# A change to a kernel

A Trainium2 kernel in raw Bass. Each change is traced through the code before it is run; then its result is given, and at the end why.

## The inputs

From the reference program:

~~~python
D_MODEL = 2048
BATCH = 1
SEQ = 256
DEPTH = 1
CTX_LEN = 256
GRID_W = 64
N_DIR = 2
D_MIX = D_MODEL
SSD_WIDTH = D_MIX // 2
GDN_WIDTH = D_MIX - SSD_WIDTH
SSD_HEAD_DIM = 64
SSD_HEADS = SSD_WIDTH // SSD_HEAD_DIM
SSD_GROUPS = 2
SSD_HEADS_PER_GROUP = SSD_HEADS // SSD_GROUPS
SSD_STATE = 128
SSD_CONV_DIM = SSD_WIDTH + 2 * SSD_GROUPS * SSD_STATE
GDN_HEAD_DIM = 128
GDN_HEADS = GDN_WIDTH // GDN_HEAD_DIM
GDN_CONV_DIM = 3 * GDN_WIDTH
CONV_K = 5
CHUNK = 128
EPS = 1e-6
OFF_XBC = D_MIX
OFF_DT = OFF_XBC + SSD_CONV_DIM
OFF_QKV = OFF_DT + N_DIR * SSD_HEADS
OFF_BETA = OFF_QKV + GDN_CONV_DIM
OFF_ALPHA = OFF_BETA + N_DIR * GDN_HEADS
IN_DIM = OFF_ALPHA + N_DIR * GDN_HEADS
DEPTH_2 = 2
ATTN_WIDTH = D_MODEL // 2
CONV_WIDTH = D_MODEL - ATTN_WIDTH
N_HEADS = 8
HEAD_DV = ATTN_WIDTH // N_HEADS
HEAD_DK = HEAD_DV // 2
N_CONV_GROUPS = 8
CONV_K_2 = 3
D_FF = 4 * D_MODEL
NUM_BUCKETS = 32
MAX_DISTANCE = 128
MAX_EXACT = NUM_BUCKETS // 2
Q_BLOCK = 128
NEG = -1e30
def setup_inputs(seed=0):
    out = dict(first_inputs(seed))
    for name, value in second_inputs(seed + 1).items():
        if name != "x":
            out[name + "_2"] = value
    return out
def setup_inputs(seed=0):
    import zlib
    import numpy as np
    out = dict(_drawn_inputs(seed))
    spreads = {}
    factors = {'conv_ssd_b': 4.064,
     'ssd_d': 2.739,
     'gdn_norm_w': 3.864,
     'q_norm_g_2': 7.083,
     'k_norm_g_2': 5.802,
     'lambda_q1_2': 2.673,
     'subln_g_2': 4.763}
    for name, (base, spread) in spreads.items():
        noise = np.random.default_rng([zlib.crc32(name.encode()), seed]).standard_normal(out[name].shape)
        drawn = base * np.exp(spread * noise) if base else spread * noise
        out[name] = jnp.asarray(drawn.astype(out[name].dtype))
    for name, factor in factors.items():
        out[name] = (out[name] * factor).astype(out[name].dtype)
    return out
~~~

## The kernel

This version passes the check below. Parts that the changes do not touch are left out, as marked.

~~~python
import math
import numpy as np
import concourse.bass as bass
from concourse import mybir
from contextlib import ExitStack
F32 = mybir.dt.float32
F32R = mybir.dt.float32r
ACT = mybir.ActivationFunctionType
ALU = mybir.AluOpType
AX = mybir.AxisListType
ds = bass.ds
P = 128
D = 2048
KT = D // P
L = 256
T = 512
C = T // P
ROW = 64
HG = 8
# ... lines 20 to 23 left out
BIG = 1e30
LEVELS = 7
PACKED = 5
B32 = 32
HEADS = 8
DK = 64
BUCKETS = 32
LAYERS = 2
LOG_EXP = "natural_log_exp_and_others"
FQ = 4
N_GATE = 16
U_ADA = 0
U_SMALL = 48 - N_GATE
U_GDN = U_SMALL + 1
U_BC = U_GDN + 4 * HG
U_SSD = U_BC + 4
U_WOUT = U_SSD + 2 * TS
U_LAYER = U_WOUT + KT
N_IN2 = 6 * HEADS
N_LAYER = N_IN2 + KT + 2 * FQ * KT
N_SEQ = U_LAYER + LAYERS * N_LAYER
N_UNITS = N_SEQ + N_GATE
RAW = 4
SUMS_AT = 10
SKEW = 48
SPL = 2
# ... lines 50 to 57 stand in the diff
CONST.update({"tri": KEEP, "pos": KEEP + 2 * P, "neg": KEEP + 4 * P, "level": LEVEL, "blk32": LEVEL + 2 * PACKED * 32,
              "minus": LEVEL + 2 * PACKED * 32 + P})
N_CONST = LEVEL + 2 * PACKED * 32 + 3 * P
# ... lines 61 to 72 left out
FILL_X = (None, (1, 9, 11), (1, 13, 15), (2, 1, 3), (2, 5, 7), (2, 10, 12), (3, 0, 2))
FILL_U = (None, ((1, 11, 13),), ((1, 15, KT), (2, 0, 1)), ((2, 3, 5),), ((2, 7, 10),), ((2, 12, KT),), ((3, 2, 3),))
# ... lines 75 to 85 left out
def constants():
    i, j = np.arange(P)[:, None], np.arange(P)[None, :]
    out = np.zeros((P, N_CONST), np.float32)
    def put(name, k, a):
        at = CONST[name] + k * P
        out[:, at:at + P] = a
    put("ident", 0, i == j)
    put("ones", 0, 1.0)
# ... lines 94 to 100 stand in the diff
        put("tri", d, le)
        put("pos", d, np.where(lt, 0.0, BIG))
        put("neg", d, np.where(le, 0.0, -BIG))
        for level in range(LEVELS):
# ... lines 105 to 107 left out
            if level < PACKED:
                at = CONST["level"] + d * PACKED * B32 + level * B32
                out[:, at:at + B32] = np.tile(((i == j) - 1.0 * off)[0:B32, 0:B32], (P // B32, 1))
# ... lines 111 to 126 left out
def stream_row(n):
    if not isinstance(n, int):
        return n + N_GATE
    if U_BC <= n < U_SSD:
        return U_BC + BC_ORDER[n - U_BC] + N_GATE
    if U_SSD < n < U_WOUT - 1:
        return n + (1 if (n - U_SSD) % 2 else -1) + N_GATE
    return ada_group(n // 4) * 4 + n % 4 if n < U_SMALL else n + N_GATE
class Unit:
    def __init__(self, c, i=0, groups=1):
        self.c, self.i, self.groups = c, i, groups
# ... lines 138 to 152 stand in the diff
    def __init__(self, eng, sem):
        self.eng, self.sem, self.base, self.n = eng, sem, 0, 0
    def begin(self, i, per, start=0):
        self.before, self.per = self.base + self.n, per
        self.base, self.n = i * per + (self.before - start * per), 0
    def end(self, turns):
# ... lines 159 to 164 left out
    def wait(self, at=None):
        self.eng.wait_ge(self.sem, self.base + self.n if at is None else at)
    def link(self, instruction):
        self.add(instruction)
        self.wait()
def build(nc, stream, x_dram, const_dram, bucket_dram, par_dram, rel_dram, out_dram, scratch):
    ctx = ExitStack()
    with ctx:
# ... lines 173 to 176 left out
        def put(name, cols, dt=F32, at=None):
            if at is None:
                at = top["at"]
                top["at"] = at + 4 * cols
            assert at + 4 * cols <= 4 * 53200, (name, at + 4 * cols - 4 * 53200)
            assert at % 32 == 0, (name, at)
            return nc.alloc_sbuf_tensor_at(name, [P, cols], dt, offset=ARENA0 + at)
        ARENA0 = nc.sbuf_base - 4 * 53200
        raw = [put(f"raw{r}", D) for r in range(RAW)]
        w_hi = [put(f"w_hi{s}", D, F32R) for s in range(SPL)]
        w_lo = [put(f"w_lo{s}", D, F32R) for s in range(SPL)]
# ... lines 188 to 190 left out
        cs = put("cs", 2 * KT)
        top["at"] += 4 * (P - SKEW - 2 * KT)
        X_RES = top["at"]
        x_res = put("x_res", KT * L)
        relb = put("relb", 16, at=4 * (RAW * D + 2 * SPL * D + P + 2 * KT * T))
# ... lines 196 to 208 left out
        scans = top["at"]
        xr = put("xr", KT * T)
        xsq = put("xsq", 2 * T)
# ... lines 212 to 219 stand in the diff
        tm = put("tm", C * P)
        gcum, gtot, gend, gexp, gdec = (put(n, C * 48) for n in ("gcum", "gtot", "gend", "gexp", "gdec"))
        gmul = put("gmul", 8)
        top["at"] = scans
        g_pad = [put(f"g_pad{j}", w) for j, w in enumerate((272, 528, 528))]
        g_acc = [put(f"g_acc{j}", w, at=X_RES + 4 * a) for j, (w, a) in enumerate(((264, 0), (520, 264), (520, 784), (264, 1304)))]
# ... lines 226 to 288 left out
        psum = [ctx.enter_context(nc.psum_tensor(f"bank{k}", [P, 512], F32)) for k in range(8)]
        def K(name, k=0, w=P):
            at = CONST[name] + k * P
            return keep[:, at:at + w] if at < KEEP else masks[:, at - KEEP:at - KEEP + w]
        def par(name, k=0, w=1):
            at = PAR[name][0]
            return pars[:, ds(at + k, w)] if not isinstance(k, int) else pars[:, at + k:at + k + w]
        IDENT, ONES = K("ident"), K("ones")
        EPS_C, QS_C, ONE_C, ZERO_C = (cols[:, k:k + 1] for k in range(4))
        raw_ready = [sem(f"raw_ready{r}") for r in range(RAW)]
# ... lines 299 to 305 stand in the diff
            dpre dexp tok_used aq_ready u32_set x32_mm x32_ready full_u uu_mm ut_ready nw_mm
            vn_mm vn_ready s_mm s_ready o_mm osq_ready oss o_rs head_done bc_ready b_turned
            bc_tok sx_pad sx_conv sx_ready sw_ready s_rows s_tok s_pre s_exp s_de_ready s_mc_ready st_mm h_ready
            y_mm z_ready scaled tile_done grp_sq grp_ss grp_rs y_hi y_ready gw_late acc_ready turned_ready flip_mm flip_read
# ... lines 310 to 320 stand in the diff
            dve.wait_ge(hi_ready, u.split)
            dve.tensor_tensor(w_lo[u.slot][:], raw[u.raw][:], w_hi[u.slot][:], ALU.subtract).then_inc(lo_ready, 1)
        def unit_mm(pe, u, hi, lo, n, comes=None, order=None, part=(0, KT)):
            if part[0] == 0:
                pe.wait_ge(lo_ready, u.split)
            acc = psum[u.bank][:, 0:n]
            first, final = (order[0], order[-1]) if order else (0, KT - 1)
            for k in (order or range(KT))[part[0]:part[1]]:
                if comes and k in comes[1]:
                    pe.wait_ge(comes[0], comes[1][k])
                wh, wl = (w[u.slot][:, k * P:(k + 1) * P] for w in (w_hi, w_lo))
                pe.matmul(acc, wh, lo[:, k, 0:n], start=(k == first), stop=False)
                pe.matmul(acc, wl, hi[:, k, 0:n], start=False, stop=False)
                last = pe.matmul(acc, wh, hi[:, k, 0:n], start=False, stop=(k == final))
            if part[1] == KT:
                last.then_inc(unit_done, 1)
        u_hi3, u_lo3 = (a[:].rearrange("p (k t) -> p k t", t=T) for a in (a_hi, a_lo))
# ... lines 338 to 344 left out
        def d3(ap, n):
            return ap.rearrange("p (a b) -> p a b", b=n)
# ... lines 347 to 357 left out
        def tiles(eng, g, per, body, own=None):
# ... lines 359 to 369 left out
        def pairs(eng, head, per=0, own=None):
# ... lines 371 to 377 left out
            if own:
                own.end(HEADS // 2 - 1)
        @block.sync
        def _(sp):
            def load(n, r):
# ... lines 383 to 411 stand in the diff
                            sp.dma_start(d3(x_res[:], L), x_dram[:, 0:L].rearrange("(k p) t -> p k t", p=P)).then_inc(S["x_loaded"], 16)
                        if n == U_LAYER + 7:
# ... lines 414 to 420 stand in the diff
                sp.dma_start(out_dram[q * 512:(q + 1) * 512, :].rearrange("(k p) t -> p k t", p=P),
                             d3(x_res[:, q * 4 * L:(q + 1) * 4 * L], L)).then_inc(S["out_done"], 16)
            sp.wait_ge(S["out_done"], 64)
            sp.wait_ge(S["rel_out"], 32)
        @block.gpsimd
        def _(pool):
# ... lines 427 to 439 stand in the diff
                last = pool.memset(g_pad[j][:], 0.0)
            last.then_inc(S["pads_set"], 1)
# ... lines 442 to 466 left out
            for e in range(2, 1 + 2 * LAYERS):
                pool.wait_ge(S["ss_mm"], e)
                own.add(pool.memset(n_acc[:], 0.0))
                ready, at = S["sx_upd"], (e - 1) * KT
                def squared(i):
                    pool.wait_ge(ready, i + (at + 1))
# ... lines 473 to 480 left out
                if e % 2 == 0:
                    l = e // 2 - 1
                    for q in range(FQ):
                        with pool.Fori(0, KT // 4) as i:
                            for j in range(4):
                                at = l * FQ * KT + q * KT + j + 1
                                pool.wait_ge(S["relu_ready"], i * 4 + at)
                                pool.wait_ge(S["mlp_ready"], i * 4 + at)
# ... lines 489 to 492 left out
        def _(pe):
            mm = pe.matmul
# ... lines 495 to 498 left out
            def turn(bank, tiles, at=0):
                for n, t in enumerate(tiles):
                    last = pe.transpose(psum[bank][:, at + n * P:at + (n + 1) * P], t, IDENT)
                return last
            def blocks(buf, d, n=4):
# ... lines 504 to 567 stand in the diff
            def head(i):
                def ahead(j, k0, k1):
                    unit_mm(pe, Unit(U_GDN + 4 + j, i), u_hi3, u_lo3, T if j in (1, 2) else L, part=(k0, k1))
                for d in range(2):
                    m = mm(psum[6 + d][:], row_of(32 + d * HG + i), rows[d][:], start=True, stop=True)
# ... lines 573 to 575 left out
                mm(psum[3][:, 0:L], ONES, g_X[:, T:T + L], start=True, stop=True).then_inc(S["g_ss"], 1)
# ... lines 577 to 628 left out
                for level in range(1, LEVELS):
                    m = within32(level) if level < PACKED else quarters32() if level == PACKED else halves64()
                    m.then_inc(S["x32_mm"], 1)
                    j, k0, k1 = FILL_X[level]
                    ahead(j, k0, k1 - 1)
                    if level == 2:
                        pe.wait_ge(S["aq_ready"], i + 1)
                        turn(2, kn).then_inc(S["nw_mm"], 1)
                        turn(3, [g_v[:, c * P:(c + 1) * P] for c in range(C)]).then_inc(S["nw_mm"], 1)
# ... lines 638 to 645 left out
                    j, k0, k1 = FILL_U[level][-1]
# ... lines 647 to 711 left out
            for t in range(TS):
# ... lines 713 to 737 left out
                for c in range(2):
                    o = [psum[7][e * 64:e * 64 + 64, c * P:(c + 1) * P] for e in range(2)]
                    for d in range(2):
                        b = (d * 2 + c) * 2
                        for e in range(2):
                            x = s_dt[:, (d * 2 + c) * P + e * 64:(d * 2 + c) * P + e * 64 + 64]
                            mm(o[e], x, s_M[:, (b + e) * P:(b + e + 1) * P], start=(c == 0 and d == 0), stop=False,
                               skip_group_check=True)
                        for e in range(2):
                            at = (d * 3 + ORDER[d].index(c) - 1) * P + e * 64
                            m = mm(o[e], s_H[:, at:at + 64], s_C[:, (b + e) * P:(b + e + 1) * P], start=False, stop=(d == 1),
                                   skip_group_check=True)
# ... lines 750 to 788 left out
            def first_normed(u, e):
                ready = (S["h_ready2"], {k: (e - 1) * KT + k + 1 for k in range(KT)})
# ... lines 791 to 795 left out
                for k in range(KT):
                    pe.wait_ge(S["x_sq"], k + 1)
                    mm(psum[2][:, 0:L], ONES, (n_sq, n_acc)[k % 2][:], start=(k == 0), stop=(k == KT - 1)
                       ).then_inc(S["x_sq_used" if k < KT - 1 else "ss_mm"], 1)
# ... lines 800 to 802 left out
            for l in range(LAYERS):
# ... lines 804 to 806 left out
                def turn_p(i, j):
                    pe.wait_ge(S["p_ready"], at(i, j))
                    turn(6, [b_s[:, L:L + P], b_s[:, 0:P], b_s[:, P:L]]).then_inc(S["pt_mm"], 1)
                def p_times_v(i, j):
# ... lines 811 to 813 left out
                    mm(psum[7][:, P:L], b_vt[:, P:L], b_pt[:, L:L + P], start=False, stop=True,
                       skip_group_check=True).then_inc(S["av_mm"], 1)
                def squares_sum(i, j):
                    pe.wait_ge(S["av_sq"], at(i, j))
                    mm(psum[7][:, L:2 * L], ONES, b_os[:], start=True, stop=True).then_inc(S["av_ss"], 1)
                def head(i, j):
# ... lines 820 to 832 left out
                    mm(psum[2][:], K("blk"), b_qs[:], start=True, stop=True).then_inc(S["qk_ss"], 1)
# ... lines 834 to 843 left out
                    turn(5, [b_v[:, 0:P], b_v[:, P:L]]).then_inc(S["vt_mm"], 1)
# ... lines 845 to 849 left out
                order = [k for k in range(KT - 1) if k != HEADS - 1] + [KT - 1, HEADS - 1]
# ... lines 851 to 856 left out
                for kind, q in MLP_ORDER:
                    if kind == "up":
                        hi, lo = h_hi3, h_lo3
                    else:
                        pe.wait_ge(S["mlp_ready"], (l * FQ + q + 1) * KT + 2)
# ... lines 862 to 873 left out
        def _(act):
            own = Chain(act, S["act_own"])
            f = act.activation
            def root(out, in_, tmp, scale, last, bias=None):
                own.link(f(tmp, in_, ACT.Ln, bias=EPS_C, scale=scale))
                f(out, tmp, ACT.Exp, bias=ZERO_C if bias is None else bias, scale=-0.5).then_inc(S[last], 1)
            act.dma_start(keep[:], const_dram[:, 0:KEEP]).then_inc(S["ld_par"], 16)
# ... lines 881 to 887 stand in the diff
                m = act.copy(rows4(g_pad[j][:, 2:PADW]), d3(bank[:, 0:L], ROW))
                if j:
# ... lines 890 to 896 stand in the diff
                m = f(d3(out[:, 0:L], ROW), rows4(g_acc[j][:, 0:264]), ACT.Silu)
                if j:
# ... lines 899 to 903 left out
            def head(i, more):
# ... lines 905 to 907 left out
                act.wait_ge(unit_done, z.n + 1)
# ... lines 909 to 922 left out
                for level in range(1, LEVELS):
# ... lines 924 to 929 left out
                    elif level == PACKED:
                        act.wait_ge(S["full_u"], i * 2 + 1)
                        for g in (2, 1, 0, 3):
                            m = act.copy(quarter(g_U, g, g % 2), d3(psum[6][g * B32:(g + 1) * B32, 0:P], B32))
                        m.then_inc(S["ut_ready"], 1)
                        act.wait_ge(S["full_u"], i * 2 + 2)
# ... lines 936 to 942 stand in the diff
                            half = d3(g_U[r, d * 512:d * 512 + 512], P)[:, :, 64 - d * 64:P - d * 64]
                            act.copy(half, d3(psum[6 + d][r, L:2 * L], 64)).then_inc(S["ut_ready"], 1)
                    if level == 2:
                        padded(u.ahead(4), 1)
                    if level in (3, 4):
                        out, kind, bank = ((g_ke, 2, 2), (g_vb, 1, 3))[level - 3]
# ... lines 949 to 955 left out
                for step in range(4):
                    for d in range(2):
                        act.wait_ge(S["vn_mm"], i * 8 + (2 * step + d + 1))
                        act.copy(g_vn[:, d * P:(d + 1) * P], psum[6 + d][:, 0:P]).then_inc(S["vn_ready"], 1)
# ... lines 960 to 966 left out
                if more:
                    own.link(silu(i, 1, 1))
# ... lines 969 to 971 left out
                act.preload_act_table_set(LOG_EXP)
                root(g_M[0][:, L:2 * L], psum[5][:, 0:L], g_M[0][:, 0:L], 1.0 / P, "o_rs")
# ... lines 974 to 986 stand in the diff
                    act.wait_ge(ld_x[k // 4], 16)
                if k >= 2:
                    act.wait_ge(S["sq0_used"], k - 1)
                f(xsq[:, (k % 2) * T:(k % 2 + 1) * T], xr[:, k * T:(k + 1) * T], ACT.Square).then_inc(S["sq0"], 1)
            act.wait_ge(S["rel_copy"], 1)
# ... lines 992 to 998 stand in the diff
                for v in range(2):
# ... lines 1000 to 1020 stand in the diff
            f(sm_e[:], sm_e[:], ACT.Ln, bias=ONE_C).then_inc(S["sm_soft"], 1)
            act.wait_ge(S["sm_mul"], 1)
# ... lines 1023 to 1032 stand in the diff
            f(gend[:], gend[:], ACT.Exp).then_inc(S["sm_exp"], 1)
# ... lines 1034 to 1040 stand in the diff
            squared()
            silu(0, 0, 2)
            act.preload_act_table_set(LOG_EXP)
# ... lines 1044 to 1047 left out
            def x_padded(u):
                act.wait_ge(unit_done, u.n + 1)
                bank = psum[u.bank]
                act.copy(rows4(s_pad[:, 2:PADW]), d3(bank[:, 0:L], ROW))
                act.copy(s_pad[:, PADW:PADW + L], bank[:, L:T]).then_inc(S["sx_pad"], 1)
# ... lines 1053 to 1059 left out
            def z_silu(i, t, u):
                act.wait_ge(unit_done, u.n + 1)
                f(x_res[:, ds(i * (2 * L) + t * L, L)], psum[u.bank][:, 0:L], ACT.Silu).then_inc(S["z_ready"], 1)
# ... lines 1063 to 1077 left out
            act.copy(s_cb[:], psum[4][:]).then_inc(S["bc_tok"], 1)
# ... lines 1079 to 1085 left out
            def y_high(q):
                act.copy(a_hi[:, q * 1024:(q + 1) * 1024], x_res[:, q * 1024:(q + 1) * 1024]).then_inc(S["y_hi"], 1)
# ... lines 1088 to 1108 left out
            def gate_load(i, j):
                row = i * 4 + (GATE_ROW + j)
# ... lines 1111 to 1114 left out
            act.wait_ge(S["scaled"], 1)
# ... lines 1116 to 1118 left out
            act.wait_ge(S["scaled"], 2)
# ... lines 1120 to 1153 left out
            for l in range(LAYERS):
# ... lines 1155 to 1168 left out
                def pt_copy(i, j):
                    act.wait_ge(S["pt_mm"], at(i, j))
                    act.copy(b_pt[:], psum[6][:, 0:3 * P]).then_inc(S["pt_ready"], 1)
                def conv_high(i, j):
                    act.wait_ge(S["conv_f32"], at(i, j))
                    act.copy(a_hi[:, ds(i * (2 * L) + (HEADS + j) * L, L)], b_co[:]).then_inc(S["conv_hi"], 1)
# ... lines 1175 to 1180 left out
                def av_hi(i, j):
                    act.wait_ge(S["attn_f32"], at(i, j))
                    act.copy(a_hi[:, ds(i * (2 * L) + j * L, L)], b_o[:]).then_inc(S["attn_hi"], 1)
                def head(i, j):
# ... lines 1185 to 1203 left out
                    act.copy(b_vt[:], psum[5][:, 0:L]).then_inc(S["vt_ready"], 1)
# ... lines 1205 to 1220 left out
                for kind, q in MLP_ORDER:
                    def turn_(i, j):
                        u = Unit(c + j, i)
                        if kind == "up":
# ... lines 1225 to 1228 left out
                            act.copy(a_hi[:, ds(tile, L)], hbuf[:, (2 + j % 2) * L:(3 + j % 2) * L]).then_inc(S["hi_relu"], 1)
# ... lines 1230 to 1236 left out
        def _(dve):
            own = Chain(dve, S["dve_own"])
            tt, ts, stt = dve.tensor_tensor, dve.tensor_scalar, dve.scalar_tensor_tensor
# ... lines 1240 to 1248 left out
                conv(g_pad[j], g_acc[j], 520 if j else 262,
                     lambda k: par("conv_gdn", i * TAPS + ((j * HG + h) * TAPS + k))).then_inc(S["conv_done"], 1)
            def conv_bc(i, h, j):
# ... lines 1252 to 1259 stand in the diff
                for k in range(KT):
                    dve.wait_ge(S["sq0"], k + 1)
                    sq = xsq[:, (k % 2) * T:(k % 2 + 1) * T]
                    if k:
                        dve.wait_ge(S["sq0_used"], k)
                        tt(rs1[:], rs1[:], sq, ALU.add).then_inc(S["sq0_used"], 1)
                    else:
                        dve.tensor_copy(rs1[:], sq).then_inc(S["sq0_used"], 1)
            def coefs(p):
                dve.wait_ge(S["ada_cols"], 2 * p + 1)
                x = slice(32 + 8 * p, 40 + 8 * p)
                tt(d3(mods[:, x], 2), d3(psum[3][:, x], 2), bc(par("b_ada", 16 + 4 * p, 4), 2), ALU.add).then_inc(S["coef_set"], 1)
                dve.wait_ge(S["coef_set"], p + 1)
                own.link(stt(d3(coef[:, 8 * p:8 * p + 8], 2), d3(mods[:, x], 2), 1.0, bc(par("pre", 4 * p, 4), 2),
                             ALU.add, ALU.mult))
            def shifts(p):
                dve.wait_ge(S["ada_cols"], 2 * p + 2)
                x = slice(8 * p, 8 * p + 8)
                tt(d3(mods[:, x], 2), d3(psum[5][:, x], 2), bc(par("b_ada", 4 * p, 4), 2), ALU.add).then_inc(S["shift_set"], 1)
                dve.wait_ge(S["shift_set"], p + 1)
            def scaled(k):
                for v in range(2):
                    x = xr[:, k * T + v * L:k * T + (v + 1) * L]
                    m = stt(x, x, coef[:, 2 * k + v:2 * k + v + 1], rs1[:, v * L:(v + 1) * L], ALU.mult, ALU.mult)
                m.then_inc(S["u_f32"], 1)
            def low(k):
                dve.wait_ge(S["u_hi"], k + 1)
                for v in range(2):
# ... lines 1288 to 1322 stand in the diff
            for d in range(2):
# ... lines 1324 to 1332 stand in the diff
            def head_cols(kind, k=0):
                return wk_g[:].rearrange("p (h k d c) -> p h k d c", k=len(KINDS_G), d=2, c=C)[:, :, kind]
            def by_head(a):
                return a.rearrange("p c (d h) -> p h d c", d=2)
            def tile_cols(kind, d):
                return wk_s[:].rearrange("p (t k d c a) -> p t k d c a", k=len(KINDS_S), d=2, c=C, a=2)[:, :, kind, d]
# ... lines 1339 to 1354 left out
            tt(sel2[:], IDENT[:, 0:HALF], IDENT[:, HALF:P], ALU.add).then_inc(S["row_ready"], 1)
            dve.wait_ge(S["row_hi"], 2)
            for d in range(2):
                tt(rows[d][HALF:P, :], psum[6 + d][HALF:P, :], rows[d][HALF:P, :], ALU.subtract).then_inc(S["row_ready"], 1)
# ... lines 1359 to 1361 left out
            def head(i, more):
# ... lines 1363 to 1376 left out
                tt(g_k[:], g_k[:], g_M[0][:, 0:T], ALU.mult).then_inc(S["kn_ready"], 1)
# ... lines 1378 to 1414 left out
                for level in range(1, LEVELS):
                    dve.wait_ge(S["x32_mm"], i * 6 + level)
                    if level < PACKED:
                        tt(packed(g_X32), packed(psum[4][:, 0:8 * B32]), packed_mask(level), ALU.mult).then_inc(S["x32_ready"], 1)
                    else:
                        k, w = ((0, P), (L, L))[level - PACKED]
                        tt(g_X32[:, 0:w], psum[4][:, k:k + w], K("minus", 0, w), ALU.mult).then_inc(S["x32_ready"], 1)
# ... lines 1422 to 1462 left out
                split_dve(dve, u.ahead(8))
                dve.wait_ge(S["o_rs"], i + 1)
                own.link(stt(g_vn[:], psum[4][:, 0:L], par("gdn_norm"), g_M[0][:, L:2 * L], ALU.mult, ALU.mult))
                z = x_res[:, ds(i * L + HG * L, L)]
                tt(z, z, g_vn[:], ALU.mult).then_inc(S["head_done"], 1)
# ... lines 1468 to 1473 stand in the diff
                head(i, i < HG - 1)
            leave(dve, 1)
# ... lines 1476 to 1478 left out
            def group_scaled(g):
# ... lines 1480 to 1483 left out
                m.then_inc(S["scaled"], 1)
            def y_low(q, n):
                dve.wait_ge(S["y_hi"], n)
                x = slice(q * 1024, (q + 1) * 1024)
                tt(a_lo[:, x], x_res[:, x], a_hi[:, x], ALU.subtract).then_inc(S["y_ready"], 1)
            conv_tile(0, 0)
            dve.wait_ge(S["bc_tok"], 1)
            for g in range(2):
                def tile(i, t, more):
# ... lines 1493 to 1544 left out
                    tt(z, z, s_y[:], ALU.mult).then_inc(S["tile_done"], 1)
# ... lines 1546 to 1555 left out
            dve.tensor_reduce(small[:, 16:20], d3(b_s[:, 0:4 * DK], DK), AX.X, ALU.add).then_inc(S["lam_d"], 1)
# ... lines 1557 to 1560 left out
            with dve.Fori(0, KT // 4) as i:
                own.begin(i, 12)
                for j in range(4):
                    dve.wait_ge(gate_in[j % 2], i * 32 + 16 * (j // 2 + 1))
                    acc = gate_acc[:, ds(i * 512, 512)]
# ... lines 1566 to 1726 left out
def kernel(**inputs):
# ... lines 1728 to 1749 left out
        for kind, q in MLP_ORDER:
# ... lines 1751 to 1754 left out
    stream = np.concatenate(parts)
# ... lines 1756 to 1760 left out
        at, w = PAR[name]
# ... lines 1762 to 1802 left out
~~~

## The check

Each version is built for the chip and then run in the instruction-level simulator with its race detector on. The run must end, and the outputs must be finite and agree with the reference within bounds. A version can fail by a data race, a semaphore race, a deadlock, NaN or inf, wrong values, a read of memory that it has not written, or a refusal by the build. The simulator fills memory that was never written with NaN and refuses most reads of bytes that still belong to an earlier tile.

## Change 1, to the kernel above

~~~diff
--- before.py
+++ after.py
@@ -50,8 +50,16 @@
 BC_ORDER = (2, 0, 1, 3)
 PAIRS = 4
 GATE_ROW = 32
-NATIVE = tuple(n for n in range(U_SMALL) if n % 4 == 2)
-SPLIT = [n for n in range(U_SMALL + SPL) if n not in NATIVE]
+QUARTERS = 4
+FIRST = U_SMALL + QUARTERS
+QUARTER_AT = (12, 21, 30, FIRST - 1)
+FRONT, _next = [], 0
+for _p in range(FIRST):
+    if _p in QUARTER_AT:
+        FRONT.append(("quarter", QUARTER_AT.index(_p)))
+    else:
+        FRONT.append(("ada", _next))
+        _next += 1
 CONST = {"ident": 0, "ones": P, "flip": 2 * P, "blk": 3 * P, "sel": 4 * P}
 KEEP = 4 * P + 8
 LEVEL = KEEP + 6 * P
@@ -94,7 +102,8 @@
     put("flip", 0, i + j == P - 1)
     put("blk", 0, i // DK == j // DK)
     for r in range(4):
-        out[r, CONST["sel"] + r % 2] = 1.0
+        for v in range(2):
+            out[r * B32 + v, CONST["sel"] + v] = 1.0
     for d in range(2):
         le = i <= j if d == 0 else i >= j
         lt = j < i if d == 0 else j > i
@@ -138,15 +147,10 @@
         self.n = c + i * (4 * groups)
         self.raw = c % RAW
         self.turn = c // RAW + i * groups
-        self.bank = c % 2
-        early = c < U_SMALL + SPL and c in SPLIT
-        order = SPLIT.index(c) if early else c - len(NATIVE)
-        self.slot = order % SPL
-        self.split = self.n - (c - order) + 1
-        if early:
-            self.frees = SPLIT[order - SPL] + 1 if order >= SPL else None
-        else:
-            self.frees = self.n - SPL + 1
+        self.bank = {U_GDN + 1: 2, U_GDN + 2: 4}.get(self.n, c % 2) if isinstance(self.n, int) else c % 2
+        self.slot = (c - U_SMALL) % SPL
+        self.split = self.n - FIRST + 1
+        self.frees = self.n - SPL + 1
     def ahead(self, k):
         return Unit(self.c + k, self.i, self.groups)
 class Chain:
@@ -212,8 +216,8 @@
         rs1 = put("rs1", T)
         ln1 = put("ln1", T)
         mrow = [put(f"mrow{k}", 512, at=X_RES + 4 * (1536 + 512 * k)) for k in range(2)]
-        c4 = put("c4", 4 * KT, F32R)
         coef = put("coef", 2 * KT)
+        c32 = put("c32", KT * B32, at=X_RES)
         sm = put("sm", T, at=X_RES + 4 * 3072)
         sm_e = put("sm_e", T, at=X_RES + 4 * 3584)
         top["at"] = scans + 4 * SMALL_AT
@@ -299,7 +303,7 @@
         ld_x = [sem(f"ld_x{r}") for r in range(4)]
         gate_in = [sem(f"gate_in{r}") for r in range(2)]
         hi_ready, lo_ready, unit_done = sem("hi_ready"), sem("lo_ready"), sem("unit_done")
-        names = """ld_par ld_masks ld_rel cols_set c_silu c_ready sq0 sq0_used x_sq x_sq_used ss1 rs1_ready coef_set shift_set
+        names = """q_hi q_lo q_done ld_par ld_masks ld_rel cols_set sq0 sq0_used x_sq x_sq_used ss1 rs1_ready coef_set shift_set
             gate_used gate_mm mo_sq mo_sq_used
             mrow_ready ada_cols u_f32 u_hi u_ready sm_lin sm_soft sm_mul sm_beta sm_turned tm_ready sm_sums
             row_mm row_hi row_ready sm_cum sm_exp left pads_set pad_ready conv_done gw_ready g_rows g_ss sq_ready gr_ready kn_ready gram ks_mm r_ready
@@ -310,11 +314,11 @@
             rel_mm rel_copy rel_out x_loaded ss_mm rs_ready h_hi_ready h_ready2 lam_e lam_d qk_f32 qk_sq rs_qk
             qk_ready qk_ss score_mm v_ready vt_mm vt_ready sc_ready p_exp p_ready pt_mm pt_ready
             av_mm av_sq av_ss av_rs attn_f32 attn_hi conv_f32 conv_hi yt_ready sx_upd relu_ready sq_relu hi_relu
-            mlp_ready x_final out_done rel_set bias_ready dve_own act_own pool_own""".split()
+            mlp_ready x_final out_done bias_ready dve_own act_own pool_own""".split()
         S = {n: sem(n) for n in names}
-        def split_act(act, u):
+        def split_act(act, u, freed=False):
             act.wait_ge(raw_ready[u.raw], (u.turn + 1) * 16)
-            if u.frees is not None:
+            if not freed:
                 act.wait_ge(unit_done, u.frees)
             act.copy(w_hi[u.slot][:], raw[u.raw][:]).then_inc(hi_ready, 1)
         def split_dve(dve, u):
@@ -383,29 +387,35 @@
                 at = stream_row(n)
                 sp.dma_start(raw[r][:], stream[ds(at, 1) if not isinstance(at, int) else slice(at, at + 1)]
                              .rearrange("a p m -> p (a m)")).then_inc(raw_ready[r], 16)
-            def free(n):
-                if n in NATIVE:
-                    sp.wait_ge(unit_done, n + 1)
+            def free(p):
+                kind, m = FRONT[p]
+                if kind == "ada":
+                    sp.wait_ge(unit_done, m + 1)
                 else:
-                    sp.wait_ge(lo_ready, Unit(n).split)
+                    sp.wait_ge(S["q_lo"], 2 * m + 2)
+            def quarter(m, r):
+                row = stream_row(U_SMALL)
+                sp.dma_start(d3(raw[r][:], D // QUARTERS), stream[row:row + 4, :, m * D // QUARTERS:(m + 1) * D // QUARTERS]
+                             .rearrange("a p m -> p a m")).then_inc(raw_ready[r], 16)
             for n in range(RAW):
                 load(n, n)
             for r in range(4):
                 sp.dma_start(d3(xr[:, r * 4 * T:(r + 1) * 4 * T], T),
                              x_dram[r * 512:(r + 1) * 512, :].rearrange("(k p) t -> p k t", p=P)).then_inc(ld_x[r], 16)
-            for n in range(RAW, U_SMALL + RAW):
-                free(n - RAW)
-                load(n, n % RAW)
-            for begin, end in ((U_SMALL // RAW + 1, U_BC // RAW), ((U_LAYER + 12) // RAW, N_SEQ // RAW)):
+            for p in range(RAW, FIRST + RAW):
+                free(p - RAW)
+                kind, n = FRONT[p] if p < FIRST else ("unit", p)
+                (quarter if kind == "quarter" else load)(n, p % RAW)
+            for begin, end in ((FIRST // RAW + 1, U_BC // RAW), ((U_LAYER + 12) // RAW, N_SEQ // RAW)):
                 with sp.Fori(begin, end) as i:
                     for r in range(RAW):
                         late = int(end == U_BC // RAW and r == U_GDN % RAW)
-                        sp.wait_ge(lo_ready, i * RAW + (r + late - RAW + 1 - len(NATIVE)))
+                        sp.wait_ge(lo_ready, i * RAW + (r + late - RAW + 1 - FIRST))
                         load(i * RAW + r, r)
                 if end == U_BC // RAW:
                     for n in range(end * RAW, (U_LAYER + 12) // RAW * RAW):
                         late = int(n in (U_BC, U_BC + RAW))
-                        sp.wait_ge(lo_ready, n + late - RAW + 1 - len(NATIVE))
+                        sp.wait_ge(lo_ready, n + late - RAW + 1 - FIRST)
                         load(n, n % RAW)
                         if n == U_WOUT + 9:
                             sp.wait_ge(S["y_ready"], 4)
@@ -414,7 +424,7 @@
                             sp.wait_ge(S["flip_read"], 8)
                             sp.dma_start(scratch[1], bias[:]).then_inc(S["rel_out"], 16)
             for n in range(N_SEQ // RAW * RAW, N_SEQ):
-                sp.wait_ge(lo_ready, n - RAW + 1 - len(NATIVE))
+                sp.wait_ge(lo_ready, n - RAW + 1 - FIRST)
                 load(n, n % RAW)
             for q in range(4):
                 sp.wait_ge(S["x_final"], 4 * (q + 1))
@@ -427,13 +437,14 @@
             own = Chain(pool, S["pool_own"])
             pool.dma_start(relb[0:BUCKETS, :], rel_dram).then_inc(S["ld_rel"], 16)
             pool.dma_start(onehot[0:BUCKETS + 1, :], bucket_dram).then_inc(S["ld_rel"], 16)
-            pool.memset(relb[BUCKETS:BUCKETS + 1, :], -BIG).then_inc(S["rel_set"], 1)
-            pool.wait_ge(S["rel_set"], 1)
+            pool.memset(relb[BUCKETS:BUCKETS + 1, :], -BIG).then_inc(S["cols_set"], 1)
+            pool.wait_ge(S["cols_set"], 1)
             pool.memset(EPS_C, EPS)
+            pool.memset(c32[:], 0.0)
             pool.memset(QS_C, -0.5 * math.log(HG * 16))
             pool.memset(ONE_C, 1.0)
             pool.memset(ZERO_C, 0.0).then_inc(S["cols_set"], 1)
-            pool.wait_ge(S["ss1"], 1)
+            pool.wait_ge(S["shift_set"], PAIRS)
             pool.dma_start(masks[:], const_dram[:, KEEP:N_CONST]).then_inc(S["ld_masks"], 16)
             pool.wait_ge(S["u_ready"], KT)
             for j in range(3):
@@ -504,64 +515,79 @@
                 return [buf[:, (d * n + c) * P:(d * n + c + 1) * P] for c in range(n)]
             pe.wait_ge(S["ld_par"], 32)
             pe.wait_ge(S["ld_rel"], 32)
-            pe.wait_ge(S["rel_set"], 1)
+            pe.wait_ge(S["cols_set"], 1)
             mm(psum[5][0:16, 0:DIST], relb[0:BUCKETS + 1, :], onehot[0:BUCKETS + 1, :], start=True, stop=True).then_inc(S["rel_mm"], 1)
             def squares():
                 pe.wait_ge(S["sq0_used"], KT)
                 mm(psum[4][:], ONES, rs1[:], start=True, stop=True).then_inc(S["ss1"], 1)
-            pe.wait_ge(S["c_ready"], 1)
+            pe.wait_ge(S["cols_set"], 3)
             def to_columns(g):
                 pe.wait_ge(S["mrow_ready"], g + 1)
                 if g >= 2:
                     pe.wait_ge(S["shift_set" if g % 2 else "coef_set"], g // 2)
                 for j in range(4):
                     at = ada_group(g) * 8 + j * 2
-                    m = mm(psum[3 + 2 * (g % 2)][:, at:at + 2], mrow[g % 2][0:4, j * P:(j + 1) * P], K("sel", 0, 2)[0:4, :],
+                    m = mm(psum[3 + 2 * (g % 2)][:, at:at + 2], mrow[g % 2][:, j * P:(j + 1) * P], K("sel", 0, 2),
                            start=True, stop=True)
                 m.then_inc(S["ada_cols"], 1)
-            def native(u, out, q):
-                pe.wait_ge(raw_ready[u.raw], (u.turn + 1) * 16)
-                for k in range(4):
-                    m = mm(out[0:2, :], cs[:, (q * 4 + k) * 2:(q * 4 + k) * 2 + 2], raw[u.raw][:, k * 512:(k + 1) * 512],
-                           start=False, stop=False)
+            def modulation(p, n):
+                g, q = n // 4, n % 4
+                pe.wait_ge(raw_ready[p % RAW], (p // RAW + 1) * 16)
+                for t in range(4):
+                    m = mm(psum[6 + g % 2][t * B32:(t + 1) * B32, :], c32[:, (q * 4 + t) * B32:(q * 4 + t + 1) * B32],
+                           raw[p % RAW][:, t * 512:(t + 1) * 512], start=(q == 0), stop=(q == 3), skip_group_check=True)
                 m.then_inc(unit_done, 1)
-            def halves(u, out, q):
-                for w, ready in ((w_hi, hi_ready), (w_lo, lo_ready)):
-                    pe.wait_ge(ready, u.split)
-                    for k in range(4):
-                        m = mm(out[0:4, :], c4[:, (q * 4 + k) * 4:(q * 4 + k) * 4 + 4], w[u.slot][:, k * 512:(k + 1) * 512],
-                               start=(q + k == 0 and w is w_hi), stop=(q * 4 + k == 15 and w is w_lo))
-                m.then_inc(unit_done, 1)
-            for g in range(2 * PAIRS):
-                for q in range(4):
-                    u = Unit(4 * g + q)
-                    (native if u.n in NATIVE else halves)(u, psum[6 + g % 2], q)
-                    if u.n == RAW + 1:
+            def quarter(m):
+                slot = m % SPL
+                for j in range(4):
+                    if j % 2 == 0:
+                        pe.wait_ge(S["q_lo"], 2 * m + j // 2 + 1)
+                    u = Unit(U_SMALL + j)
+                    n = L if j == 1 else T
+                    acc = psum[u.bank][:, 0:n]
+                    for i in range(4):
+                        k = 4 * m + i
+                        if j == 0:
+                            pe.wait_ge(S["u_ready"], k + 1)
+                        wh, wl = (w[slot][:, (j * 4 + i) * P:(j * 4 + i + 1) * P] for w in (w_hi, w_lo))
+                        pe.matmul(acc, wh, u_lo3[:, k, 0:n], start=(k == 0), stop=False)
+                        pe.matmul(acc, wl, u_hi3[:, k, 0:n], start=False, stop=False)
+                        last = pe.matmul(acc, wh, u_hi3[:, k, 0:n], start=False, stop=(k == KT - 1))
+                    if m == QUARTERS - 1:
+                        last.then_inc(unit_done, 1)
+                if m < QUARTERS - 1:
+                    last.then_inc(S["q_done"], 1)
+            done = 0
+            for p, (kind, n) in enumerate(FRONT):
+                if kind == "quarter":
+                    to_columns(done)
+                    done += 1
+                    quarter(n)
+                else:
+                    modulation(p, n)
+                    if n == RAW + 1:
                         squares()
-                    if q == 2 and g:
-                        to_columns(g - 1)
-            to_columns(2 * PAIRS - 1)
-            def first_unit(j, k0=0, k1=KT):
-                unit_mm(pe, Unit(U_GDN + j), u_hi3, u_lo3, T if j in (1, 2) else L, part=(k0, k1))
-            unit_mm(pe, Unit(U_SMALL), u_hi3, u_lo3, T, comes=(S["u_ready"], {k: k + 1 for k in range(KT)}))
-            first_unit(0)
-            first_unit(1, 0, 4)
+                    if n // 4 > done:
+                        to_columns(done)
+                        done += 1
+            def first_gate(k0, k1):
+                unit_mm(pe, Unit(U_GDN + 3), u_hi3, u_lo3, L, part=(k0, k1))
+            first_gate(0, 2)
             pe.wait_ge(S["sm_beta"], 1)
-            turn(2, [sm_e[:, c * P:(c + 1) * P] for c in range(C)]).then_inc(S["sm_turned"], 1)
-            first_unit(1, 4, KT)
+            turn(5, [sm_e[:, c * P:(c + 1) * P] for c in range(C)]).then_inc(S["sm_turned"], 1)
+            first_gate(2, 6)
             pe.wait_ge(S["tm_ready"], 1)
             pe.wait_ge(S["ld_masks"], 16)
             log = d3(tm[:], P)[:, :, 0:48]
             for d in range(2):
                 mm(d3(psum[3][:, d * 192:d * 192 + 192], 48), K("tri", d), log, start=True, stop=True)
-            mm(d3(psum[4][:, 0:192], 48), ONES, log, start=True, stop=True).then_inc(S["sm_sums"], 1)
+            mm(d3(psum[5][:, 0:192], 48), ONES, log, start=True, stop=True).then_inc(S["sm_sums"], 1)
             for d in range(2):
                 for c in range(C):
                     for g in (slice(0, HALF), slice(HALF, P)):
                         m = mm(psum[6 + d][g, c * P:(c + 1) * P], tm[:, c * P:c * P + HALF], K("tri", d), start=True, stop=True)
             m.then_inc(S["row_mm"], 1)
-            first_unit(2)
-            first_unit(3)
+            first_gate(6, KT)
             def row_of(r):
                 return sel2[:, r:r + 1].broadcast_to([P, P])
             pe.wait_ge(S["row_ready"], 3)
@@ -881,7 +907,7 @@
             act.dma_start(pars[:, 0:N_PAR], par_dram).then_inc(S["ld_par"], 16)
             def quarter(a, g, d):
                 return d3(a[g * B32:(g + 1) * B32, d * 512:d * 512 + 512], P)[:, :, (g ^ 1) * B32:(g ^ 1) * B32 + B32]
-            def padded(u, j, split=True):
+            def padded(u, j, split=2):
                 v = u.ahead(j)
                 act.wait_ge(unit_done, v.n + 1)
                 bank = psum[v.bank]
@@ -890,7 +916,7 @@
                     m = act.copy(g_pad[j][:, PADW:PADW + L], bank[:, L:T])
                 m.then_inc(S["pad_ready"], 1)
                 if split:
-                    split_act(act, v.ahead(2))
+                    split_act(act, v.ahead(split))
             def silu(i, k, j):
                 out = (g_q, g_k, g_v)[j]
                 act.wait_ge(S["conv_done"], i * 3 + (k * 3 + j + 1))
@@ -936,7 +962,7 @@
                         for g in (1, 2):
                             m = act.copy(quarter(g_T, g, 1 - g % 2), d3(psum[5][g * B32:(g + 1) * B32, 0:P], B32))
                         m.then_inc(S["ut_ready"], 1)
-                        padded(u.ahead(4), 2, False)
+                        padded(u.ahead(4), 2, 0)
                     else:
                         for d in range(2):
                             r = slice(d * 64, d * 64 + 64)
@@ -974,13 +1000,10 @@
                 if not more:
                     act.wait_ge(S["conv_done"], i * 3 + 4)
                     padded(Unit(U_BC + 3), 0)
-            act.wait_ge(S["cols_set"], 1)
+            act.wait_ge(S["cols_set"], 2)
             act.wait_ge(S["ld_par"], 32)
             own.link(f(cs[:], par("c", 0, 2 * KT), ACT.Silu))
-            act.copy(d3(c4[:], 4)[:, :, 0:2], d3(cs[:], 2)).then_inc(S["c_silu"], 1)
-            for n in range(RAW):
-                if n not in NATIVE:
-                    split_act(act, Unit(n))
+            act.copy(d3(c32[:], B32)[:, :, 0:2], d3(cs[:], 2)).then_inc(S["cols_set"], 1)
             act.preload_act_table_set(LOG_EXP)
             for k in range(KT):
                 if k % 4 == 0:
@@ -992,7 +1015,7 @@
             act.dma_start(scratch[0], by_dist[0:16, :]).then_inc(S["rel_out"], 16)
             def modulation_row(g):
                 act.wait_ge(unit_done, 4 * g + 4)
-                act.copy(mrow[g % 2][0:4, :], psum[6 + g % 2][0:4, :]).then_inc(S["mrow_ready"], 1)
+                act.copy(mrow[g % 2][:], psum[6 + g % 2][:]).then_inc(S["mrow_ready"], 1)
             def high(k):
                 act.wait_ge(S["u_f32"], k + 1)
                 act.wait_ge(S["shift_set"], k // 4 + 1)
@@ -1000,21 +1023,31 @@
                     x = slice(k * T + v * L, k * T + (v + 1) * L)
                     m = f(a_hi[:, x], xr[:, x], ACT.Identity, bias=mods[:, 2 * k + v:2 * k + v + 1])
                 m.then_inc(S["u_hi"], 1)
-            for n in range(RAW, U_SMALL + 2):
-                if n not in NATIVE:
-                    split_act(act, Unit(n))
-                if n == RAW + 2:
-                    act.wait_ge(S["ss1"], 1)
-                    root(rs1[:], psum[4][:], ln1[:], 1.0 / D, "rs1_ready")
-                if n % 4 == 1 and n > 4:
-                    modulation_row(n // 4 - 1)
-                k = (n - 12) // 8 * 4 + n % 4
-                if n >= 12 and n % 8 >= 4:
-                    high(k)
-            for k in range(KT - 4, KT):
+            def quarter_high(m):
+                p = QUARTER_AT[m]
+                act.wait_ge(raw_ready[p % RAW], (p // RAW + 1) * 16)
+                if m >= SPL:
+                    act.wait_ge(S["q_done"], m - SPL + 1)
+                for h in range(2):
+                    x = slice(h * D // 2, (h + 1) * D // 2)
+                    act.copy(w_hi[m % SPL][:, x], raw[p % RAW][:, x]).then_inc(S["q_hi"], 1)
+            modulation_row(0)
+            act.wait_ge(S["ss1"], 1)
+            root(rs1[:], psum[4][:], ln1[:], 1.0 / D, "rs1_ready")
+            for m in range(QUARTERS):
+                modulation_row(2 * m + 1)
+                if m < QUARTERS - 1:
+                    for k in range(4 * m, 4 * m + 4):
+                        high(k)
+                    modulation_row(2 * m + 2)
+                    quarter_high(m)
+            high(KT - 4)
+            quarter_high(QUARTERS - 1)
+            for k in range(KT - 3, KT):
                 high(k)
+            act.wait_ge(S["q_done"], QUARTERS - 1)
+            split_act(act, Unit(U_GDN + 3), True)
             act.wait_ge(S["sm_lin"], 1)
-            split_act(act, Unit(U_SMALL + 2))
             own.link(f(sm_e[:], sm[:], ACT.Abs))
             own.link(f(sm_e[:], sm_e[:], ACT.Exp, scale=-1.0))
             f(gmul[:, 0:1], par("a_log"), ACT.Exp)
@@ -1023,10 +1056,11 @@
             f(sm_e[64:96, :], sm[64:96, :], ACT.Exp, scale=-1.0).then_inc(S["sm_beta"], 1)
             act.wait_ge(S["pads_set"], 1)
             act.wait_ge(S["rel_out"], 16)
-            padded(Unit(U_GDN), 0)
+            padded(Unit(U_GDN), 0, 0)
             act.wait_ge(S["sm_turned"], 1)
-            act.copy(tm[:], psum[2][:]).then_inc(S["tm_ready"], 1)
-            padded(Unit(U_GDN), 1)
+            act.copy(tm[:], psum[5][:]).then_inc(S["tm_ready"], 1)
+            padded(Unit(U_GDN), 1, 0)
+            split_act(act, Unit(U_GDN + 4))
             act.wait_ge(S["sm_cum"], 1)
             f(gexp[:], gcum[:], ACT.Exp)
             f(gdec[:], gtot[:], ACT.Exp)
@@ -1034,7 +1068,7 @@
             act.wait_ge(S["row_mm"], 1)
             for d in range(2):
                 act.copy(rows[d][:], psum[6 + d][:]).then_inc(S["row_hi"], 1)
-            padded(Unit(U_GDN), 2)
+            padded(Unit(U_GDN), 2, 0)
             silu(0, 0, 0)
             own.link(silu(0, 0, 1))
             act.wait_ge(S["r_ready"], 1)
@@ -1252,8 +1286,6 @@
                 dve.wait_ge(S["pad_ready"], i * 3 + (h * 3 + j + 1))
                 conv(g_pad[j % 3], g_acc[j], 520 if j in (1, 2) else 262,
                      lambda k: par("conv_ssd", (8 + BC_ORDER[j]) * TAPS + k)).then_inc(S["conv_done"], 1)
-            dve.wait_ge(S["c_silu"], 1)
-            tt(d3(c4[:], 4)[:, :, 2:4], d3(cs[:], 2), d3(c4[:], 4)[:, :, 0:2], ALU.subtract).then_inc(S["c_ready"], 1)
             dve.wait_ge(S["rel_mm"], 1)
             dve.tensor_copy(by_dist[0:16, :], psum[5][0:16, 0:DIST]).then_inc(S["rel_copy"], 1)
             def square_sum():
@@ -1288,35 +1320,31 @@
                     x = slice(k * T + v * L, k * T + (v + 1) * L)
                     m = stt(a_lo[:, x], xr[:, x], mods[:, 2 * k + v:2 * k + v + 1], a_hi[:, x], ALU.add, ALU.subtract)
                 m.then_inc(S["u_ready"], 1)
-            for n in range(U_SMALL + 2):
-                if n not in NATIVE:
-                    split_dve(dve, Unit(n))
-                if n == RAW - 1:
-                    square_sum()
-                if n == 7:
-                    dve.wait_ge(S["rs1_ready"], 1)
-                if n % 8 == 7:
-                    coefs(n // 8)
-                if n % 8 == 3 and n > 8:
-                    shifts(n // 8 - 1)
-                if n >= 8 and n % 8 < 4 and n < U_SMALL:
-                    scaled((n // 8 - 1) * 4 + n % 8)
-                if n >= 13 and (n - 13) % 8 < 4:
-                    low((n - 13) // 8 * 4 + (n - 13) % 8)
-            for k in range(KT - 4, KT):
-                scaled(k)
-            shifts(PAIRS - 1)
-            for k in range(KT - 4, KT):
-                low(k)
+            def quarter_low(m, h):
+                dve.wait_ge(S["q_hi"], 2 * m + h + 1)
+                x = slice(h * D // 2, (h + 1) * D // 2)
+                tt(w_lo[m % SPL][:, x], raw[QUARTER_AT[m] % RAW][:, x], w_hi[m % SPL][:, x], ALU.subtract).then_inc(S["q_lo"], 1)
+            square_sum()
+            dve.wait_ge(S["rs1_ready"], 1)
+            for m in range(QUARTERS):
+                coefs(m)
+                for k in range(4 * m, 4 * m + 4):
+                    scaled(k)
+                if m:
+                    quarter_low(m - 1, 0)
+                    quarter_low(m - 1, 1)
+                shifts(m)
+                for k in range(4 * m, 4 * m + 4):
+                    low(k)
+                    if m == QUARTERS - 1 and k % 4 < 2:
+                        quarter_low(m, k % 4)
             dve.wait_ge(unit_done, U_SMALL + 1)
             ts(sm[:], psum[0][:], par("sign"), par("dt_bias"), ALU.mult, ALU.add).then_inc(S["sm_lin"], 1)
-            split_dve(dve, Unit(U_SMALL + 2))
+            split_dve(dve, Unit(U_GDN + 3))
             dve.wait_ge(S["sm_soft"], 1)
             own.add(stt(sm[:], sm[:], 0.0, sm_e[:], ALU.max, ALU.add))
             own.link(tt(gmul[:, 1:2], gmul[:, 0:1], par("mul"), ALU.mult))
             ts(sm_e[:], sm[:], gmul[:, 1:2], None, ALU.mult).then_inc(S["sm_mul"], 1)
-            dve.wait_ge(S["ld_masks"], 16)
-            split_dve(dve, Unit(U_GDN + 2))
             conv_head(0, 0, 0)
             dve.wait_ge(S["sm_sums"], 1)
             cum3, tot3, end3, exp3, dec3 = (d3(a[:], 48) for a in (gcum, gtot, gend, gexp, gdec))
@@ -1324,9 +1352,8 @@
                 b = d3(psum[3][:, d * 192:d * 192 + 192], 48)
                 dve.tensor_copy(cum3[:, :, d * 16:d * 16 + 16], b[:, :, d * 16:d * 16 + 16])
                 own.add(dve.tensor_copy(cum3[:, :, 32 + d * 8:40 + d * 8], b[:, :, 32 + d * 8:40 + d * 8]))
-            own.link(dve.tensor_copy(gtot[:], psum[4][:, 0:192]))
+            own.link(dve.tensor_copy(gtot[:], psum[5][:, 0:192]))
             tt(gend[:], gtot[:], gcum[:], ALU.subtract).then_inc(S["sm_cum"], 1)
-            split_dve(dve, Unit(U_GDN + 3))
             conv_head(0, 0, 1)
             dve.wait_ge(S["sm_exp"], 1)
             tm3 = d3(tm[:], P)
@@ -1468,6 +1495,7 @@
                 if not more:
                     conv_bc(i, 1, 3)
                     split_dve(dve, Unit(U_SSD + 1))
+            dve.wait_ge(S["ld_masks"], 16)
             split_dve(dve, Unit(U_GDN + 4))
             conv_head(0, 0, 2)
             for i in range(HG):
~~~

### Trace

1. The hunks in order.
- Constants: NATIVE and SPLIT go. QUARTERS 4, FIRST = 36, QUARTER_AT = (12, 21, 30, 35) and the list FRONT come in.
- `sel`: its ones move to rows 32r+v.
- Unit: new bank, slot, split and frees.
- Buffers: c4 goes. `c32 = put("c32", KT * B32, at=X_RES)` comes in.
- Semaphores: q_hi, q_lo, q_done are added. c_silu, c_ready and rel_set go; cols_set takes their place.
- SP: 36 front loads, four of them quarters, with new lo_ready offsets.
- Pool: relb memset increments cols_set, c32 is memset, masks wait on shift_set.
- PE: modulation in four column tiles of psum 6/7, units 32..35 done in quarters, turn and sums move to psum 5.
- ACT: c32 copy, full-height mrow copy, quarter_high, fewer splits.
- DVE: quarter_low, and the ld_masks wait moves.

2. FRONT. Positions 0..11 are ada 0..11, 12 is quarter 0, 13..20 are ada 12..19, 21 is quarter 1, 22..29 are ada 20..27, 30 is quarter 2, 31..34 are ada 28..31, 35 is quarter 3. That is 32 ada units (U_SMALL = 48-16 = 32) and 4 quarters. SP at p = 36 calls free(32), ada 29, so it waits unit_done 30. At p = 39 it calls free(35) and waits q_lo 8. Slots agree with p % 4.

3. The quarter layout. `raw` viewed as [P, 4, 512] takes stream rows 48..51, columns m*512 on. PE reads `(j * 4 + i) * P`, block k = 4m+i of unit 32+j. `stream_row` leaves 32..35 unpermuted. Values line up.

4. Can PE, ACT and DVE deadlock? At n = 4 PE calls to_columns(0), at n = 8 to_columns(1), at p = 12 to_columns(2). That needs mrow_ready 3. ACT reaches modulation_row(2) after high(0..3), which need u_f32 up to 4 (coefs(0), ada_cols 1) and shift_set 1 (ada_cols 2). Both are already given. DVE then does coefs(1) on ada_cols 3, scaled(4..7), then quarter_low(0). PE gets q_lo 1 and u_ready 4 from low(0..3).
Middle: n = 16 gives to_columns(3), p = 21 gives to_columns(4), n = 24 gives (5), p = 30 gives (6). quarter_high(2) waits q_done 1, given at p = 12.
Last: p = 35 gives to_columns(7), which needs mrow_ready 8 from unit_done 32. DVE then passes shifts(3), low(12), quarter_low(3, 0), low(13), quarter_low(3, 1). ACT does high(12), quarter_high(3), high(13). No cycle appears.

5. unit_done reaches 32 from modulation and 36 from the last quarter. `dve.wait_ge(unit_done, U_SMALL + 1)` is 33, the j = 0 result. Unit 36 has split 1 and slot 0. ACT waits q_done 3 and passes freed=True. Slot 0 was last read by quarter 2, which is q_done 3. That fits. Unit 37 uses slot 1 and waits unit_done 36, after quarter 3.

6. Banks. Unit 36 goes to bank 0, still read by `ts(sm[:], psum[0][:]...)`. PE waits lo_ready 1, raised by split_dve, which follows the read on the strict-FIFO DVE queue. Group 2 rewrites psum 6 from n = 8; to_columns(0) at n = 4 has waited mrow_ready 1. Group 3 starts after to_columns(2). Bank 4 for unit 35 follows the root read of psum 4, because q_hi and q_lo come after it.

7. Modulation accumulation. Each t writes 32 partitions, one quadrant, with start on q = 0. The Trainium skill's PSUM page puts the zero region at bank × quadrants written, so the four starts do not clear each other. mrow then holds partials at rows 32t+v, and `sel` has ones exactly there. All 128 rows are written, since c32 has 32 columns per tile and 30 of them are the memset zeros.

8. cols_set counts. Pool raises 1, waits 1, raises 2 on ZERO_C. ACT waits 2, then raises 3. PE waits 1, then 3. Each value can come from one increment only. The c32 memset precedes ZERO_C on pool, and each core works its own partitions in order.

9. Where does c32 lie? It takes 512 columns from X_RES. The other early tenants placed with `X_RES` in their offset are mrow at +1536 and +2048, sm at +3072 and sm_e at +3584.
Then relb: `at=4 * (RAW * D + 2 * SPL * D + P + 2 * KT * T)` = 4*(8192 + 8192 + 128 + 16384) = 4*32896.
X_RES is the running top. raw takes 8192 columns, w_hi and w_lo 8192. cs takes 32, and the line after it adds P - SKEW - 32 = 48. Lines 188 to 190 are left out. The names a_hi and a_lo, each [P, KT*T], account for 16384, and the `P - SKEW` term implies 48 columns of skew. The sum is 8192 + 8192 + 16384 + 48 + 32 + 48 = 32896. That equals relb's offset, the `+ P` included. The hidden lines are inferred, but the match is exact. So relb, 16 columns on partitions 0..32, is the start of c32.

10. The accesses to those bytes. Pool issues `pool.dma_start(relb[0:BUCKETS, :], rel_dram)`, never waits for ld_rel, memsets row 32, waits cols_set 1, then runs `pool.memset(c32[:], 0.0)`. The DMA write completes only at its semaphore, so DMA and memset write the same 16 columns unordered.
PE waits ld_rel 32 and cols_set 1, then reads `relb[0:BUCKETS + 1, :]` in the first matmul. cols_set 1 comes before the c32 memset, and nothing makes pool wait for rel_mm. The read and the memset are unordered as well. The memset would usually land first or during the DMA, and it always wipes the -BIG row unless PE reads earlier.
ACT's copy into c32 columns 0, 1 of each 32 also waits only cols_set 2 and ld_par, so it too can meet relb.

11. Does an earlier wait order it after all? Pool's next wait is shift_set, later than the memset. ACT's rel_copy wait comes after its c32 copy. Neither closes it.

12. Remaining places. Masks now load after shift_set 4. PE waits ld_masks before `K("tri", d)`, and DVE waits it before its own later mask uses. psum 5 for the turn follows the last shifts, through sm_beta. Nothing fails in these places.

13. Weighing. The order of the front, the counts and the banks hold. The overlap of c32 with relb is unordered on every schedule and comes among the first instructions. The detector should report it before any wrong bias values reach an output. The forecast is a data race. The remaining doubt is the left-out allocation lines.

Verdict before the run: it fails with a data race (chance of passing: 13 in 100).

### Result

The version failed with a data race.

~~~text
RaceCondition: Single-core race (core 0)
WRITE(c32_79) without proper synchronization with prior op WRITE(relb_61) that updates ld_rel to 16, but this WRITE only waited on ld_rel >= 0. The prior op is SDMA packets on SWDGE queue 0 (qPoolDynamic) engines 0,1,2,3,4,5,6,7,8,9,10,11,12,13,14,15 (#0 on engine 0).
Prior Instruction I-451 :  PL DMACopy out=[dt.float32@relb_61_set:[[16, 32], [1, 16]]] in=[dt.float32@rel_set:[[16, 32], [1, 16]]] queue=qPoolDynamic mode=Copy oob_is_err=True cce_op=AluOpType.bypass single_packet=False ant_dge_precooked=False  update:S[ld_rel]+=16
Current Instruction I-456 :  PL Memset out=[dt.float32@c32_79_set:[[512, 128], [1, 512]]] mode=Const constant=0 
~~~

## Trying a fix

Steps 9 and 10 found it: I-456, Pool's 512-column memset of c32_79, waits only on ld_rel >= 0 although I-451 writes relb_61's 16 columns until 16. Columns 2560..3071, between mrow and sm, hold no printed early tenant; waiting alone would likely leave neighbouring by_dist exposed.

~~~diff
--- before.py
+++ after.py
@@ -218,5 +218,5 @@
         mrow = [put(f"mrow{k}", 512, at=X_RES + 4 * (1536 + 512 * k)) for k in range(2)]
         coef = put("coef", 2 * KT)
-        c32 = put("c32", KT * B32, at=X_RES)
+        c32 = put("c32", KT * B32, at=X_RES + 4 * 2560)
         sm = put("sm", T, at=X_RES + 4 * 3072)
         sm_e = put("sm_e", T, at=X_RES + 4 * 3584)
~~~

The 512 columns of c32 exactly fill the gap from the end of mrow at 2560 to sm at 3072, inside x_res and on a 32-byte boundary, so relb is no longer touched. Later writers of the gap follow the modulation. No count changes. The risks are an early tenant placed there by a left-out line, likely onehot or by_dist if any, and a second fault in the reordered front that the first one hid. Chance of passing: 77 in 100.

The patched version passed the check.

The pass confirms that moving `c32` off `relb`'s columns removes the reported race; it does not show what the left-out lines place in columns 2560 to 3071 at other times, and the patched version was not run on a chip. The patch cures the fault, adds no wait and keeps the whole change. The remark that `by_dist` likely neighbours `relb` is a guess at left-out lines, which no run tested.

## Why change 1 failed

The deciding rule is from the Trainium skill's DMA page: a DMA's data has landed only once its completion semaphore has its full increment. Issuing the DMA and the memset from Pool therefore orders nothing between them.

Before the change, `c4` had space of its own in the scans area.

A chip would be exposed too: the memset can zero bias-table entries or the -BIG row before PE reads them, or a late DMA can overwrite `c32` (not run).

The trace in hindsight. The forecast of a data race was right, by the reported pair. Steps 9 and 10 decided it: the offset sum, and the missing `ld_rel` wait before the memset. Step 9 rested on left-out lines for `a_hi`, `a_lo` and the 48-column skew; the message, which reports `c32` meeting `relb`, settles that overlap. Step 10's words on which write would usually land first are a guess that no run shows.

To carry over. When a change places a new buffer at a fixed offset in a shared region, turn every other `at=` expression into columns, also those written without the region's name, and check that every access to the bytes shared with an overlapping buffer, by DMA or by an engine, is ordered before the first write of the new buffer or after its last use.
